# A change to a kernel

A Trainium2 kernel in raw Bass. Each change is traced through the code before it is run; then its result is given, and at the end why.

## The inputs

From the reference program:

~~~python
D_MODEL = 1024
BATCH = 1
SEQ = 512
DEPTH = 2
D_FF = 4 * D_MODEL
EPS = 1e-6
NEG_BIG = -1e30
M_HEADS = 4
M_DIM = D_MODEL // 16
M_WIDTH = M_HEADS * M_DIM
M_CONV = 4
M_CHUNK = 128
A_HEADS = 4
A_DIM = D_MODEL // 16
A_WIDTH = A_HEADS * 2 * A_DIM
ROT_DIM = A_DIM // 4
ROPE_THETA = 500000.0
Q_BLOCK = 128
H_HEADS = 4
H_DK = D_MODEL // 16
H_DV = D_MODEL // 16
H_WIDTH = H_HEADS * H_DV
H_CHUNK = 64
D_MIX = M_WIDTH + A_WIDTH + H_WIDTH
M_COLS = 4 * M_WIDTH + 2 * M_HEADS
A_COLS = 3 * A_WIDTH
H_COLS = 4 * H_WIDTH
D_IN = M_COLS + A_COLS + H_COLS
N_A_LAYERS = DEPTH // 2
N_B_LAYERS = DEPTH - N_A_LAYERS
D_FF_2 = ((8 * D_MODEL // 3 + 255) // 256) * 256
N_FFN_PER_LAYER = 2
POOL_WINDOWS = (2, 4, 8, 16)
POOL_GROUPS = len(POOL_WINDOWS)
POOL_GROUP_DIM = D_MODEL // POOL_GROUPS
ATTN_GROUPS = ((128, 1), (512, 4), (2048, 16))
N_ATTN_GROUPS = len(ATTN_GROUPS)
HEAD_DIM = 64
HEADS_PER_GROUP = D_MODEL // (2 * HEAD_DIM)
O_WIDTH = HEADS_PER_GROUP * HEAD_DIM
def setup_inputs(seed=0):
    out = dict(first_inputs(seed))
    for name, value in second_inputs(seed + 1).items():
        if name != "x":
            out[name + "_2"] = value
    return out
def setup_inputs(seed=0):
    import zlib
    import numpy as np
    out = dict(_drawn_inputs(seed))
    spreads = {}
    factors = {'mlstm_norm_g': 22.603,
     'diff_q_norm_g': 4.649,
     'diff_k_norm_g': 4.394,
     'diff_subln_g': 4.06,
     'hgrn_lb_param': 2.904,
     'hgrn_norm_g': 24.03,
     'kv_norm_gain_2': 61.357,
     'norm2_g': 2.84,
     'pool_scale_2': 23.56,
     'norm_gain_2': 4.376}
    for name, (base, spread) in spreads.items():
        noise = np.random.default_rng([zlib.crc32(name.encode()), seed]).standard_normal(out[name].shape)
        drawn = base * np.exp(spread * noise) if base else spread * noise
        out[name] = __import__('jax').numpy.asarray(drawn.astype(out[name].dtype))
    for name, factor in factors.items():
        out[name] = (out[name] * factor).astype(out[name].dtype)
    return out
~~~

## The kernel

This version passes the check below. Parts that the changes do not touch are left out, as marked.

~~~python
import math
from collections import namedtuple
import numpy as np
import concourse.bass as bass
from concourse import mybir
F32 = mybir.dt.float32
F32R = mybir.dt.float32r
BF16 = mybir.dt.bfloat16
U8 = mybir.dt.uint8
I32 = mybir.dt.int32
ALU = mybir.AluOpType
ACT = mybir.ActivationFunctionType
AX = mybir.AxisListType
P = 128
D = 1024
T = 512
DEPTH = 2
KC = D // P
HD = 64
# ... lines 20 to 27 left out
POOL_WINDOWS = (2, 4, 8, 16)
LEVELS = (1, 2, 4, 8, 16, 32, 64)
# ... lines 30 to 41 left out
def constants():
    c = np.zeros((P, N_CONST, P), np.float32)
    k, q = np.arange(P)[None, :], np.arange(P)[:, None]
    c[:, C_IDENT] = np.eye(P)
    c[:, C_BLOCK] = (k // HD) == (q // HD)
    c[:, C_CAUSAL] = np.where(k <= q, 0, NEG)
    c[:, C_PAST] = np.where(k >= q, 0, NEG)
    c[:, C_CAUSAL4] = np.where((k <= q) & (k % 4 == q % 4), 0, NEG)
    c[:, C_LATER] = np.where(q > k, -NEG, 0)
    for m, half, width in ((C_ROT_A, 8, 16), (C_ROT_B, 32, 64)):
        for p in range(P):
            r = p % HD
            if r < half:
                c[p + half, m, p] = -1
            elif r < width:
                c[p - half, m, p] = 1
# ... lines 58 to 67 stand in the diff
    p = np.arange(P)
    freq = inv_b[p % 32][:, None].astype(np.float32)
    ang = np.arange(T, dtype=np.float32)[None, :] * inv_a[:, None]
    rot = np.zeros((P, 2, T), np.float32)
    turned = p % HD < 2 * half
    rot[:, 0] = np.where(turned[:, None], np.cos(ang)[p % half], 1)
    rot[:, 1] = np.where(turned[:, None], np.sin(ang)[p % half], 0)
    t = np.arange(T)
    inv_count = np.stack([1.0 / np.minimum(t + 1, w) for w in POOL_WINDOWS]).astype(np.float32)
    level = np.zeros((P, len(LEVELS), P), np.float32)
    s, u = np.arange(P)[:, None], np.arange(P)[None, :]
    for n, b in enumerate(LEVELS):
        level[:, n] = (s // (2 * b) == u // (2 * b)) & (s // b % 2 == 0) & (u // b % 2 == 1)
    wsel = np.zeros((56, 4, 4, P), np.float32)
    for i in range(4):
        for g in range(3):
# ... lines 84 to 90 stand in the diff
X_AT = RING_AT + 6 * SLOT * 4
XH_AT = X_AT + KC * TILE
XL_AT = XH_AT + KC * TILE
BIG_AT = XL_AT + KC * TILE
SMALL_AT = BIG_AT + 44 * TILE
END = 229344
Phase = namedtuple("Phase", "name first count nk tiles evac norm")
def phases():
# ... lines 99 to 132 left out
    at, before, last, base = [], [], {}, 4
# ... lines 134 to 148 left out
    def tick(self, *event, by=1):
        self.n += by
        if event:
            self.values[(self.name, event)] = self.n
        return self.handle
# ... lines 154 to 163 left out
    def wait_ge(self, signal, value):
        if self.counting:
            return
        if self.through.get(signal.name, 0) < value:
            self.through[signal.name] = value
            self.e.wait_ge(signal.handle, value)
# ... lines 170 to 207 left out
class Kernel:
    def __init__(self, nc, dram):
        self.nc, self.dram, self.values, self.signals = nc, dram, {}, []
        at = nc.alloc_sbuf_tensor_at
        self.raw = [at(f"raw{s}", [P, SLOT], F32, offset=RING_AT + s * SLOT * 4) for s in range(2)]
        self.whi = [at(f"whi{s}", [P, SLOT], F32R, offset=RING_AT + (2 + s) * SLOT * 4) for s in range(2)]
        self.wlo = [at(f"wlo{s}", [P, SLOT], F32R, offset=RING_AT + (4 + s) * SLOT * 4) for s in range(2)]
        self.x = at("x", [P, KC, T], F32, offset=X_AT)
        self.xh = at("xh", [P, KC, T], F32R, offset=XH_AT)
        self.xl = at("xl", [P, KC, T], F32R, offset=XL_AT)
        self.scr = at("scr", [P, 2 * KC, T], F32, offset=XH_AT)
        self.u = at("u", [P, U_TILES, T], F32, offset=BIG_AT)
        self.mh = at("mh", [P, KC, T], F32R, offset=BIG_AT + 28 * TILE)
        self.ml = at("ml", [P, KC, T], F32R, offset=BIG_AT + 36 * TILE)
        self.spare = at("spare", [P, 2 * KC, T], F32, offset=BIG_AT + 28 * TILE)
        self.ah = at("ah", [P, 16, T], F32R, offset=BIG_AT)
        self.al = at("al", [P, 16, T], F32R, offset=BIG_AT + 16 * TILE)
        self.al2 = at("al2", [P, 12, T], F32R, offset=BIG_AT + 12 * TILE)
        self.f_own = at("f", [P, KC, T], F32, offset=BIG_AT + 26 * TILE)
        self.qkv = at("qkv", [P, 36, T], F32, offset=BIG_AT)
        self.oh = at("oh", [P, 4, T], F32R, offset=BIG_AT + 36 * TILE)
# ... lines 229 to 241 stand in the diff
        self.gate_b = self.keep("gate_b", [4, 4], F32)
        self.lb = self.keep("lb", [P, 8], F32)
        self.tiny = self.keep("tiny", [P, 64], F32)
        assert self.small <= END, self.small - END
        self.bank = [nc.alloc_psum_tensor(f"bank{i}", [P, T], F32) for i in range(8)]
        self.x_landed, self.parameters = self.new_signal("x_landed"), self.new_signal("parameters_landed")
        self.raw_landed = [self.new_signal("raw_landed0"), self.new_signal("raw_landed1")]
# ... lines 249 to 258 left out
        self.d_pe, self.d_v, self.d_a = self.new_signal("diff_product"), self.new_signal("diff_vector"), self.new_signal("diff_curve")
# ... lines 260 to 268 left out
    def keep(self, name, shape, dtype):
        size = math.prod(shape[1:]) * {U8: 1, BF16: 2}.get(dtype, 4)
        t = self.nc.alloc_sbuf_tensor_at(name, shape, dtype, offset=self.small)
        self.small += -(-size // 32) * 32
        return t
# ... lines 274 to 281 left out
    def mm(self, out, lhsT, rhs, start=True, stop=True):
        return self.pe.e.matmul(out, lhsT, rhs, start=start, stop=stop, skip_group_check=True)
# ... lines 284 to 513 left out
    def dve_dense(self, name):
# ... lines 515 to 518 left out
        for j in range(ph.count):
# ... lines 520 to 540 left out
            for t in range(tiles):
                self.v.wait_ge(self.tile_done, self.tile_done[(u, t) if ph.tiles else u])
                read = self.tile_read.tick(u, t)
# ... lines 544 to 546 left out
    def dve_tile(self, ph, j, t, bank, read):
        v, name, evac, u = self.v, ph.name, ph.evac, ph.first + j
        jj, key = j * ph.tiles + t, (u, t)
        if evac == "gates":
            self.dve_rs()
            v.e.tensor_tensor(self.spare[0:4, 13, :], bank[0:4, :], self.rs[0:4, :], ALU.mult)
            v.e.tensor_tensor(self.spare[0:4, 14, :], bank[32:36, :], self.rs[0:4, :], ALU.mult).then_inc(read, 1)
        elif evac in ("scaled", "keys", "values", "queries", "pooled"):
            self.dve_rs()
            v.e.tensor_tensor(self.evacuated(name, j, t), bank[:], self.rs[:], ALU.mult).then_inc(read, 1)
            if evac == "pooled":
                self.dve_pooled(ph, j, t)
        elif evac in ("residual", "residual_last"):
            x = self.x[:, jj, :]
            v.e.tensor_tensor(x, bank[:], x, ALU.add).then_inc(read, 1)
            if evac == "residual_last":
                self.dve_square(key, jj)
                v.wait_ge(self.part_a, self.part_a["hi", u, t])
                v.e.scalar_tensor_tensor(self.xl[:, jj, :], x, self.gain(SPLIT_GAIN[name], jj), self.xh[:, jj, :].bitcast(F32),
                                         ALU.mult, ALU.subtract).then_inc(self.part_v.tick(CONSUMER[name], jj), 1)
        elif evac == "relu":
            self.dve_rs()
            v.e.scalar_tensor_tensor(self.ta[t][:], bank[:], 0.0, self.rs[:], ALU.max, ALU.mult).then_inc(read, 1)
            v.wait_ge(self.part_a, self.part_a["hi", u, t])
            v.e.tensor_tensor(self.al[:, jj, :], self.tb[t][:], self.ah[:, jj, :].bitcast(F32),
                              ALU.subtract).then_inc(self.part_v.tick(CONSUMER[name], jj), 1)
        elif evac == "swiglu":
# ... lines 574 to 577 left out
            v.e.tensor_tensor(r[:], bank[:], self.rs[:], ALU.mult).then_inc(read, 1)
            if t == 1:
                v.wait_ge(self.tile_read, self.tile_read[u, 1])
                v.wait_ge(self.part_a, self.part_a["silu", u])
                v.e.tensor_tensor(r[:], r[:], self.tb[0][:], ALU.mult).then_inc(self.part_v.tick("gated", u), 1)
                v.wait_ge(self.part_v, self.part_v["gated", u])
                v.wait_ge(self.part_a, self.part_a["hi", u])
                v.e.tensor_tensor(self.al2[:, j, :], r[:], self.ah[:, j, :].bitcast(F32),
                                  ALU.subtract).then_inc(self.part_v.tick(CONSUMER[name], j), 1)
        elif evac == "grouped":
# ... lines 588 to 590 left out
            v.e.tensor_scalar(self.ta[t][:], bank[:], self.gain(R_POOL, jj), None, ALU.mult).then_inc(read, 1)
            v.wait_ge(self.part_a, self.part_a["hi", u, t])
            v.wait_ge(self.tile_read, self.tile_read[u, t])
            v.e.tensor_tensor(self.xl[:, jj, :], self.ta[t][:], self.xh[:, jj, :].bitcast(F32),
                              ALU.subtract).then_inc(self.part_v.tick(CONSUMER[name], jj), 1)
        else:
            dst = self.f(name)[:, jj, :]
            if evac.startswith("f_add"):
                v.e.tensor_tensor(dst, bank[:], dst, ALU.add).then_inc(read, 1)
            else:
                v.e.tensor_copy(dst, bank[:]).then_inc(read, 1)
# ... lines 602 to 605 left out
    def dve_square(self, key, jj):
# ... lines 607 to 609 left out
        v.e.tensor_tensor(self.sqacc[:], self.sqacc[:], self.tb[1][:], ALU.add).then_inc(self.part_v.tick("added", *key), 1)
# ... lines 611 to 613 left out
    def dve_pooled(self, ph, j, t):
# ... lines 615 to 622 left out
        while w < POOL_WINDOWS[j]:
            dst = s[n % 2]
            v.e.tensor_copy(dst[:, 0:w], src[:, 0:w])
            v.e.tensor_tensor(dst[:, w:T], src[:, w:T], src[:, 0:T - w], ALU.add).then_inc(self.part_v.tick(), 1)
# ... lines 627 to 631 left out
        v.wait_ge(self.counts, self.counts["all"])
        v.e.tensor_tensor(dst, src, self.u[:, 14 + j, :], ALU.mult).then_inc(self.part_v.tick(), 1)
        v.wait_ge(self.part_v, self.part_v.n)
        v.e.tensor_tensor(dst, dst, own, ALU.subtract).then_inc(self.part_v.tick("window", u, t), 1)
        v.wait_ge(self.part_v, self.part_v.n)
        v.wait_ge(self.part_a, self.part_a["hi", u, t])
        v.e.tensor_tensor(self.ml[:, 2 * j + t, :], dst, self.mh[:, 2 * j + t, :].bitcast(F32),
                          ALU.subtract).then_inc(self.part_v.tick("pool_group", 2 * j + t), 1)
    def act_norm(self):
        a, n = self.a, self.norms
        a.wait_ge(self.norm_v, self.norm_v["mean", n])
        a.e.activation(self.tiny[:, 4:8], self.tiny[:, 0:4], ACT.Sqrt).then_inc(self.norm_a.tick("root", n), 1)
        self.norms += 1
    def act_dense(self, name):
        ph = PHASES[name]
        for j in range(ph.count):
            u = ph.first + j
            self.act_hi(u + 1)
# ... lines 650 to 655 stand in the diff
                self.act_hi(u + 2)
            for t in range(ph.tiles):
                self.act_tile(ph, j, t)
            self.unit = u + 1
    def act_tile(self, ph, j, t):
        a, name, evac, u = self.a, ph.name, ph.evac, ph.first + j
        jj = j * ph.tiles + t
        if name.startswith("in_ah") and j < 4:
            l = int(name[5])
            if j:
                a.wait_ge(self.d_pe, self.d_pe["sums", l, j - 1])
            a.wait_ge(self.d_v, self.d_v["turn", l, j, t])
            a.e.activation(self.turn_parts()[3][t], self.bank[FIRST_BANK[u] + t][:], ACT.Square).then_inc(self.d_a.tick("square", l, j, t), 1)
        elif evac == "residual_last":
# ... lines 670 to 672 left out
            a.e.activation(self.xh[:, jj, :], x, ACT.Copy, scale=self.gain(SPLIT_GAIN[name], jj)).then_inc(self.part_a.tick("hi", u, t), 1)
        elif evac in ("f_last", "f_add_last"):
# ... lines 675 to 678 left out
        elif evac == "relu":
# ... lines 680 to 682 left out
            a.e.activation(self.tb[t][:], self.ta[t][:], ACT.Square).then_inc(self.part_a.tick("square", u, t), 1)
            a.wait_ge(self.part_a, self.part_a["square", u, t])
            a.e.activation(self.ah[:, jj, :], self.tb[t][:], ACT.Copy).then_inc(self.part_a.tick("hi", u, t), 1)
        elif evac == "swiglu":
            if t == 0:
# ... lines 688 to 690 left out
                a.e.activation(self.tb[0][:], self.ta[0][:], ACT.Silu).then_inc(self.part_a.tick("silu", u), 1)
            else:
                a.wait_ge(self.part_v, self.part_v["gated", u])
                a.e.activation(self.ah[:, j, :], self.ta[1][:], ACT.Copy).then_inc(self.part_a.tick("hi", u), 1)
        elif evac == "pooled":
            n = len(bin(POOL_WINDOWS[j])) - 3
            a.wait_ge(self.part_v, self.part_v["window", u, t])
            a.e.activation(self.mh[:, 2 * j + t, :], self.u[:, 8 + 2 * t + n % 2, :], ACT.Copy).then_inc(self.part_a.tick("hi", u, t), 1)
        elif evac == "grouped":
            a.wait_ge(self.tile_read, self.tile_read[u, t])
            a.e.activation(self.xh[:, jj, :], self.ta[t][:], ACT.Copy).then_inc(self.part_a.tick("hi", u, t), 1)
        elif evac in ("keys", "values") and t == 0 and u > PHASES["k"].first:
            self.act_spill(2 * (u - 1 - PHASES["k"].first))
        elif evac == "queries" and t == 0:
            for tile in (2 * j, 12 + 2 * j):
                a.e.dma_start(self.qkv[:, 12 + tile:14 + tile, :],
                              self.dram["kv"][tile:tile + 2].rearrange("j p t -> p j t")).then_inc(self.reloaded[j].tick("all", by=16), 16)
    def act_square(self, src, u, t, jj):
# ... lines 709 to 711 left out
        a.e.activation(self.tb[1][:], src, ACT.Square).then_inc(self.part_a.tick("square", u, t), 1)
    def act_spill(self, tile):
        a = self.a
        a.wait_ge(self.tile_read, self.tile_read[PHASES["k"].first + tile // 2])
        a.e.dma_start(self.dram["kv"][tile:tile + 2].rearrange("j p t -> p j t"),
                      self.qkv[:, tile:tile + 2, :]).then_inc(self.spilled.tick("all", by=16), 16)
# ... lines 718 to 735 left out
    def dve_add_square(self, n, j):
# ... lines 737 to 742 left out
        v.e.tensor_tensor(self.sqacc[:], self.sqacc[:], self.tb[j % 2][:], ALU.add).then_inc(self.part_v.tick("x added", n, j), 1)
    def dve_low(self, n, j, gain, consumer):
# ... lines 745 to 747 left out
        v.e.scalar_tensor_tensor(self.xl[:, j, :], self.x[:, j, :], self.gain(gain, j), self.xh[:, j, :].bitcast(F32),
                                 ALU.mult, ALU.subtract).then_inc(self.part_v.tick(consumer, j), 1)
    def act_post_norm(self, gain, next_gain):
        a, n = self.a, self.norms
        self.act_norm()
        for j in range(KC):
# ... lines 754 to 757 left out
            a.e.activation(self.xh[:, j, :], x, ACT.Copy, scale=self.gain(next_gain, j)).then_inc(self.part_a.tick("x hi", n, j), 1)
            if j == 0:
                a.e.activation(self.sqacc[:], x, ACT.Square).then_inc(self.part_a.tick("x square", n, j), 1)
            else:
                if j > 2:
                    a.wait_ge(self.part_v, self.part_v["x added", n, j - 2])
                a.e.activation(self.tb[j % 2][:], x, ACT.Square).then_inc(self.part_a.tick("x square", n, j), 1)
    def sp_start(self):
        sp, d = self.sp, self.dram
        rows = self.u[:, 26, 0:2 * P].rearrange("p (a n) -> p a n", a=2)
        def load(dst, src):
            sp.e.dma_start(dst, src).then_inc(self.parameters.tick("all", by=16), 16)
# ... lines 770 to 775 left out
        for at, src in ((R_NORM1, long(d["norm1_g"])), (R_NORM2, long(d["norm2_g"])),
                        (R_GAIN2, d["norm_gain_2"].rearrange("l g (c p) -> (l g c) p", p=P))):
            load(rows[at:at + src.shape[0], 0, :], src)
        for at, src in ((R_KV, d["kv_norm_gain_2"].rearrange("(c p) -> c p", p=P)), (R_POOL, long(d["pool_scale_2"])),
                        (R_CONV, d["mlstm_conv_w"].rearrange("l k (c p) -> (l k c) p", p=P)),
                        (R_LB, long(d["hgrn_lb_param"])), (R_SUB, d["diff_subln_g"])):
            load(rows[at - P:at - P + src.shape[0], 1, :], src)
        for at, name in ((R_MN, "mlstm_norm_g"), (R_QN, "diff_q_norm_g"), (R_KN, "diff_k_norm_g"), (R_HN, "hgrn_norm_g")):
# ... lines 784 to 789 left out
    def pe_start(self):
        pe, bank = self.pe, self.bank[5]
        rows, n = self.u[:, 26, 0:2 * P].rearrange("p (a n) -> p a n", a=2), N_ROWS - P
        pe.wait_ge(self.parameters, self.parameters["all"])
# ... lines 794 to 796 left out
        for j in range(KC):
            bank = self.bank[4 + j % 4]
            if j == 1:
                pe.wait_ge(self.start_v, self.start_v["cols"])
# ... lines 801 to 805 left out
    def dve_start(self):
# ... lines 807 to 809 left out
        v.e.tensor_copy(self.cols[:], self.bank[5][:, 0:N_ROWS]).then_inc(self.start_v.tick("cols"), 1)
        v.wait_ge(self.parameters, self.parameters["all"])
# ... lines 812 to 815 left out
        v.wait_ge(self.start_v, self.start_v["cols"])
# ... lines 817 to 820 left out
        v.e.tensor_scalar(self.cols[:, R_QN:R_QN + 2], self.cols[:, R_QN:R_QN + 2], HD ** -0.5, None,
# ... lines 822 to 828 left out
        self.dve_start_low(KC - 1)
    def dve_start_low(self, j):
        v = self.v
        v.wait_ge(self.part_a, self.part_a["start hi", j])
        v.wait_ge(self.start_v, self.start_v["x", j])
        v.e.scalar_tensor_tensor(self.xl[:, j, :], self.x[:, j, :], self.gain(R_NORM1, j), self.xh[:, j, :].bitcast(F32),
                                 ALU.mult, ALU.subtract).then_inc(self.part_v.tick("in_m0", j), 1)
    def act_start(self):
# ... lines 837 to 842 stand in the diff
            a.e.activation(self.xh[:, j, :], x, ACT.Copy, scale=self.gain(R_NORM1, j)).then_inc(self.part_a.tick("start hi", j), 1)
            if j >= 2:
                a.wait_ge(self.part_g, self.part_g["start", j - 2])
            a.e.activation(self.tb[j % 2][:], x, ACT.Square).then_inc(self.part_a.tick("start square", j), 1)
    def pool_start(self):
        g = self.g
        g.wait_ge(self.start_v, self.start_v["cleared"])
        for j in range(KC):
# ... lines 851 to 853 left out
            g.e.tensor_tensor(self.sqacc[:], self.sqacc[:], self.tb[j % 2][:], ALU.add).then_inc(self.part_g.tick("start", j), 1)
# ... lines 855 to 865 left out
    def act_store(self):
        a = self.a
        for j in range(KC):
            a.wait_ge(self.out_pe, self.out_pe[j])
            a.e.activation(self.xt()[:, :, j * P:j * P + P], self.bank[4 + j % 2][:].rearrange("p (b t) -> p b t", b=NB),
                           ACT.Copy).then_inc(self.out_a.tick(j), 1)
    def sp_store(self):
        sp = self.sp
        for j in range(KC):
            sp.wait_ge(self.out_a, self.out_a[j])
            sp.e.dma_start(self.dram["out"][0].rearrange("(b p) d -> p b d", p=P)[:, :, j * P:j * P + P],
                           self.xt()[:, :, j * P:j * P + P]).then_inc(self.stored.tick("all", by=16), 16)
        sp.wait_ge(self.stored, self.stored.n)
    def act_rstd(self, s, tag, tiles, squares):
# ... lines 880 to 893 left out
        cols = squares[0][:, 0:NB * 2 * len(tiles)]
        a.e.activation(cols, cols, ACT.Sqrt).then_inc(a_sig.tick(*tag, "roots"), 1)
# ... lines 896 to 898 left out
    def pe_rstd(self, s, tag, tiles, squares, rows, bank):
        pe, n, w = self.pe, len(squares), 2 * len(tiles)
        v_sig, pe_sig, a_sig = s
        ps, cols = self.bank[bank], squares[0][:, 0:NB * 2 * len(tiles)]
# ... lines 903 to 923 left out
    def dve_rstd(self, s, tag, tiles, squares, rows, bank):
        v, n, w = self.v, len(squares), 2 * len(tiles)
        v_sig, pe_sig, a_sig = s
        ps, cols = self.bank[bank], squares[0][:, 0:NB * 2 * len(tiles)]
# ... lines 928 to 931 left out
        v.e.tensor_copy(rows[0:w, :], ps[0:w, :]).then_inc(v_sig.tick(*tag, "sums"), 1)
# ... lines 933 to 935 left out
        v.e.tensor_scalar(cols, ps[:, 0:NB * w], 1.0 / HD, EPS, ALU.mult, ALU.add).then_inc(v_sig.tick(*tag, "means"), 1)
# ... lines 937 to 939 left out
        v.e.reciprocal(cols, cols).then_inc(v_sig.tick(*tag, "inverses"), 1)
# ... lines 941 to 943 left out
        v.e.tensor_copy(rows[0:w, :], ps[0:w, :]).then_inc(v_sig.tick(*tag, "rstd"), 1)
# ... lines 945 to 952 left out
        return t.rearrange("p (b d) -> p b d", b=NB)
    def pe_mlstm(self, l):
        pe, done, v, a = self.pe, self.m_pe, self.m_v, self.m_a
        s_bank, row_bank, *sum_banks = [self.bank[b] for b in (4, 5, 6, 7)]
        sp, weights, enb, den, rows = self.mlstm_parts()
        r0, r1, r2 = [self.spare[0:4, k, :] for k in (13, 14, 15)]
        hot = self.tb[1][0:4, :].rearrange("p (h n) -> p h n", h=4)
# ... lines 960 to 965 stand in the diff
        last.then_inc(done.tick("source", l), 1)
        yield
        for _ in range(4):
            yield
        def weigh(h):
            if h == 0:
                pe.wait_ge(v, v["columns", l])
            elif h == 2:
# ... lines 974 to 977 left out
            self.mm(row_bank[:], hot[:, h, :], r1).then_inc(done.tick("top", l, h), 1)
# ... lines 979 to 991 left out
        for i in range(2):
# ... lines 993 to 995 left out
            pe.wait_ge(a, a["below", l, 0] if i else a["weights", l, 0])
# ... lines 997 to 1000 left out
            for e in range(2):
# ... lines 1002 to 1007 left out
                for b in range(NB):
# ... lines 1009 to 1016 left out
                    pe.wait_ge(v, v["weighted", l, h, b])
                    for j in range(b + 1):
                        src = wt[:, j, b * P:b * P + P]
                        first, final = b == 0 and j == 0, b == NB - 1 and j == b
                        last = self.mm(sum_banks[e][:, b * P:b * P + P], vt[e][:, j * P:j * P + P], src, first, final)
                    last.then_inc(done.tick("sums", l, h, b), 1)
                    next(ahead, None)
# ... lines 1024 to 1030 stand in the diff
        pe.wait_ge(a, a["below", l, 1])
        yield from self.pe_rstd((v, done, a), ("norm", l), [self.u[:, MV + i, :] for i in range(2)],
# ... lines 1033 to 1039 stand in the diff
        s_bank, row_bank, *sum_banks = [self.bank[b] for b in (4, 5, 6, 7)]
        sp, weights, enb, den, rows = self.mlstm_parts()
        md = sp(12)
        r0, r1, r2 = [self.spare[0:4, k, :] for k in (13, 14, 15)]
        ones, hot = self.tb[0][0:4, :], self.tb[1][0:4, :].rearrange("p (h n) -> p h n", h=4)
        acol = self.tiny[:, 16:32]
        yield from self.projected(f"gates{l}", 0)
        v.e.memset(ones, 1.0)
        v.e.memset(self.by_block(sp(8))[:, :, HD:P], 1.0)
        v.e.memset(self.by_block(sp(9))[:, :, 0:HD], 1.0).then_inc(done.tick("ones", l), 1)
# ... lines 1050 to 1056 left out
        v.e.scalar_tensor_tensor(r2, r1, -1.0, r1, ALU.mult, ALU.max).then_inc(done.tick("forget size", l), 1)
# ... lines 1058 to 1061 left out
        v.e.scalar_tensor_tensor(r1, r1, 0.0, r2, ALU.min, ALU.subtract).then_inc(done.tick(), 1)
        v.wait_ge(done, done.n)
        v.e.tensor_tensor_scan(r2, ones, r1, 0.0, ALU.mult, ALU.add).then_inc(done.tick(), 1)
        v.wait_ge(done, done.n)
        v.e.tensor_tensor(r0, r0, r2, ALU.subtract).then_inc(done.tick("source", l), 1)
# ... lines 1067 to 1069 left out
        v.e.tensor_tensor(r2, r2, r1, ALU.add).then_inc(done.tick("below", l), 1)
# ... lines 1071 to 1073 left out
        v.e.tensor_copy(acol, row_bank[:, 0:16]).then_inc(done.tick("columns", l), 1)
# ... lines 1075 to 1125 left out
        for i in range(2):
            yield
            v.wait_ge(pe, pe["rstd", l, i])
            self.dve_into_mix(done, a, i, self.u[:, MV + i, :], self.gain(R_MN, l), self.bank[4 + i], self.u[:, MO + i, :], ("mixed", l, i))
    def act_mlstm(self, l):
        a, done, pe, v = self.a, self.m_a, self.m_pe, self.m_v
        s_bank, row_bank, *sum_banks = [self.bank[b] for b in (4, 5, 6, 7)]
        sp, weights, enb, den, rows = self.mlstm_parts()
        md, r2 = sp(12), self.spare[0:4, 15, :]
# ... lines 1135 to 1138 left out
        a.e.activation(r2, r2, ACT.Exp, scale=-1.0).then_inc(done.tick("exp", l), 1)
        yield
        a.wait_ge(done, done["exp", l])
        a.e.activation(r2, r2, ACT.Ln, bias=1.0).then_inc(done.tick("log", l), 1)
# ... lines 1143 to 1219 left out
    def act_tables(self, l):
        a, done, v, t = self.a, self.d_a, self.d_v, self.tiny
# ... lines 1222 to 1229 left out
        a.e.dma_start(self.u[:, HQ:HQ + 2, :].rearrange("p a t -> p (a t)"), self.dram["rot"]).then_inc(self.d_landed.tick("rot", l, by=16), 16)
        a.e.dma_start(vectors, self.dram["diff_lambda"][l:l + 1].rearrange("l a n -> l (a n)").to_broadcast([P, 4 * HD])
                      ).then_inc(self.d_landed.tick("all", l, by=16), 16)
# ... lines 1233 to 1236 left out
    def dve_tables(self, l):
        v, done, a, t = self.v, self.d_v, self.d_a, self.tiny
# ... lines 1239 to 1243 left out
        v.wait_ge(self.d_landed, self.d_landed["all", l])
# ... lines 1245 to 1254 left out
        v.e.tensor_tensor(t[:, 36:37], t[:, 35:36], t[:, 34:35], ALU.subtract).then_inc(done.tick(), 1)
# ... lines 1256 to 1260 left out
        v, done, u = self.v, self.d_v, PHASES[f"in_ah{l}"].first + j
# ... lines 1262 to 1269 left out
    def pe_partner(self, l, j):
        pe, u = self.pe, PHASES[f"in_ah{l}"].first + j
        part = self.turn_parts()[2]
        for t in range(2):
            pe.wait_ge(self.d_a, self.d_a["square", l, j, t])
            self.mm(self.bank[FIRST_BANK[u] + t][:], self.c(C_ROT_A), part[t]).then_inc(self.d_pe.tick("partner", l, j, t), 1)
    def dve_partner(self, l, j):
        v, done, u = self.v, self.d_v, PHASES[f"in_ah{l}"].first + j
        v.wait_ge(done, done["turn", l, j, 1])
        for t, signal in ((0, done.tick("turned", l, j)), (1, done.tick("second turned", l, j) if j == 3 else self.tile_read.tick(u, 1))):
            tile = self.u[:, AQ + 2 * j + t, :]
            v.wait_ge(self.d_pe, self.d_pe["partner", l, j, t])
            v.e.tensor_tensor(tile, self.bank[FIRST_BANK[u] + t][:], tile, ALU.add).then_inc(signal, 1)
    def pe_head_sums(self, l, j):
        pe, u = self.pe, PHASES[f"in_ah{l}"].first + j
        square = self.turn_parts()[3]
        pe.wait_ge(self.d_v, self.d_v["turned", l, j])
# ... lines 1287 to 1289 left out
        last.then_inc(self.d_pe.tick("sums", l, j), 1)
    def dve_head_sums(self, l, j):
        v, done, u = self.v, self.d_v, PHASES[f"in_ah{l}"].first + j
        bank, rows = self.bank[FIRST_BANK[u]], self.diff_parts()[1][0:16, :]
        v.wait_ge(self.d_pe, self.d_pe["sums", l, j])
        read = self.tile_read.tick(u, 0)
        if j < 3:
            self.tile_read.tick(u, by=0)
        if j == 0:
            v.e.tensor_copy(rows, bank[0:16, :]).then_inc(read, 1)
        else:
            v.e.tensor_tensor(rows, bank[0:16, :], rows, ALU.add).then_inc(read, 1)
# ... lines 1302 to 1306 left out
    def head_norm_parts(self, l):
        u = PHASES[f"in_ah{l}"].first + 3
        return self.bank[FIRST_BANK[u] + 1], self.diff_parts()[1], self.turn_parts()[3][0][:, 0:NB * 16], u
    def pe_head_columns(self, l):
        pe, v = self.pe, self.d_v
        ps, rows, cols, u = self.head_norm_parts(l)
        pe.wait_ge(v, v["second turned", l, 3])
        pe.wait_ge(v, v["sums", l])
        for b in range(NB):
            last = pe.e.transpose(ps[:, 16 * b:16 * b + 16], rows[0:16, b * P:b * P + P], self.const[0:16, C_IDENT, 0:16])
        last.then_inc(self.d_pe.tick("columns", l), 1)
    def dve_head_means(self, l):
        v = self.v
        ps, rows, cols, u = self.head_norm_parts(l)
        v.wait_ge(self.d_pe, self.d_pe["columns", l])
        v.e.tensor_scalar(cols, ps[:, 0:NB * 16], 1.0 / HD, EPS, ALU.mult, ALU.add).then_inc(self.d_v.tick("means", l), 1)
    def act_head_roots(self, l):
        a = self.a
        ps, rows, cols, u = self.head_norm_parts(l)
        a.wait_ge(self.d_v, self.d_v["means", l])
        a.e.activation(cols, cols, ACT.Sqrt).then_inc(self.d_a.tick("roots", l), 1)
    def dve_head_inverses(self, l):
        v = self.v
# ... lines 1330 to 1335 stand in the diff
        pe.wait_ge(self.d_v, self.d_v["inverses", l])
        for b in range(NB):
            last = pe.e.transpose(ps[0:16, b * P:b * P + P], cols[:, 16 * b:16 * b + 16], self.c(C_IDENT))
        last.then_inc(self.d_pe.tick("rows", l), 1)
    def dve_head_rows(self, l):
        v = self.v
        ps, rows, cols, u = self.head_norm_parts(l)
# ... lines 1343 to 1349 stand in the diff
        at, p0, p1 = bufs[3 * n:3 * n + 3]
        s_banks, o_bank = [self.bank[b] for b in banks[0:2]], self.bank[banks[2]]
        st = self.tiny[:, 40 + 8 * n:48 + 8 * n]
        pe.wait_ge(self.tile_read, self.tile_read[PHASES[f"in_ah{l}"].first + (5 if n else 9)])
        pe.wait_ge(self.tile_read, self.tile_read[PHASES[f"in_ah{l}"].first + 3])
        pe.wait_ge(self.d_v, self.d_v["lambda", l])
        pe.wait_ge(self.m_v, self.m_v["mixed", l, 1])
        for h in (n, n + 2):
            q_rot, k_rot, vt = [self.u[:, first + h, :] for first in (AQ, AK, AV)]
# ... lines 1359 to 1365 stand in the diff
            for b in range(NB):
                last = pe.e.transpose(o_bank[:, b * P:b * P + P], vt[:, b * P:b * P + P], self.c(C_IDENT))
            last.then_inc(done.tick("tokens", l, h), 1)
            yield
            for qb in range(NB):
                w = (qb + 1) * P
                pe.wait_ge(v, v["scaled", l, h, 1])
                if qb:
                    pe.wait_ge(a, a["turned", l, h, qb - 1])
                for e, bank in enumerate(s_banks):
                    part = slice(e * HD, e * HD + HD)
                    self.mm(bank[:, 0:w], q_rot[part, qb * P:w], k_rot[part, 0:w], True, False)
                for e, bank in enumerate(s_banks):
                    last = self.mm(bank[:, qb * P:w], self.ident16(), self.mask16(CAUSAL), False, True)
# ... lines 1380 to 1410 left out
    def dve_heads(self, l, n, banks):
        v, done, pe, a = self.v, self.dh_v[n], self.dh_pe[n], self.dh_a[n]
        bufs, rows = self.diff_parts()
        at, p0, p1 = bufs[3 * n:3 * n + 3]
        s_banks, o_bank = [self.bank[b] for b in banks[0:2]], self.bank[banks[2]]
        st, first_sum = self.tiny[:, 40 + 8 * n:48 + 8 * n], self.tiny[:, 56 + 4 * n:60 + 4 * n]
        for h in (n, n + 2):
            q_rot, k_rot = [self.u[:, first + h, :] for first in (AQ, AK)]
            yield
            for k, u in enumerate((q_rot, k_rot)):
                v.wait_ge(pe, pe["rstd", l, h, k])
                v.e.tensor_tensor(u, s_banks[k][:], u, ALU.mult).then_inc(done.tick("scaled", l, h, k), 1)
            yield
            for qb in range(NB):
# ... lines 1425 to 1435 left out
                v.wait_ge(self.d_v, self.d_v["lambda", l])
# ... lines 1437 to 1453 left out
            v.e.scalar_tensor_tensor(col, s_banks[1][:, 0:NB], 1.0 / (2 * HD), square, ALU.mult, ALU.mult).then_inc(done.tick(), 1)
# ... lines 1455 to 1471 left out
    def act_heads(self, l, n, banks):
        a, done, pe, v = self.a, self.dh_a[n], self.dh_pe[n], self.dh_v[n]
        bufs, rows = self.diff_parts()
        at, p0, p1 = bufs[3 * n:3 * n + 3]
        s_banks, o_bank = [self.bank[b] for b in banks[0:2]], self.bank[banks[2]]
        st, first_sum = self.tiny[:, 40 + 8 * n:48 + 8 * n], self.tiny[:, 56 + 4 * n:60 + 4 * n]
        for h in (n, n + 2):
# ... lines 1479 to 1514 left out
            a.e.activation(self.mh[:, 2 + h, :], p0, ACT.Copy).then_inc(done.tick("mixed", l, h), 1)
            yield
    def dve_lower_bounds(self):
        v, done, t, lb = self.v, self.h_v, self.tiny, self.lb
        p = [self.cols[:, R_LB + 2 * l:R_LB + 2 * l + 2] for l in range(DEPTH)]
        def step(instruction):
# ... lines 1521 to 1523 left out
        for l in range(DEPTH):
            v.e.tensor_tensor(t[:, 2 + 2 * l:4 + 2 * l], p[l], t[:, 0:2], ALU.subtract).then_inc(done.tick("bounds"), 1)
# ... lines 1526 to 1540 left out
    def pe_hgrn(self, l, banks):
        pe, done, v, a = self.pe, self.h_pe, self.h_v, self.h_a
        b, dd, z, at, kt, qs, ks, st, keep, rows, out = self.hgrn_parts()
        x_bank, y_bank = both = [self.bank[k] for k in banks]
        pe.wait_ge(self.tile_read, self.tile_read[PHASES[f"in_ah{l}"].first + 9])
        for i in range(2):
# ... lines 1547 to 1567 left out
            for n in range(len(LEVELS)):
                zn = z[n % 2]
                pe.wait_ge(v, v["z", l, i, n])
                pe.wait_ge(v, v["level", l, i, n - 1, 1] if n else v["same", l, i, 1])
                for c in range(NB):
                    for e in range(2):
                        part, blk = slice(e * HD, e * HD + HD), slice(c * P, c * P + P)
                        last = self.mm(both[e][:, blk], zn[part, blk], zn[part, blk], c == 0, c == NB - 1)
                        if c == NB - 1:
                            last.then_inc(done.tick("level", l, i, n, e), 1)
# ... lines 1578 to 1585 left out
            pe.wait_ge(v, v["level", l, i, len(LEVELS) - 1, 0])
# ... lines 1587 to 1590 left out
            pe.wait_ge(v, v["level", l, i, len(LEVELS) - 1, 1])
            pe.wait_ge(a, a["keys", l, i])
            for e in range(2):
                for c in range(NB):
                    blk = slice(c * P, c * P + P)
                    last = self.mm(x_bank[e * HD:e * HD + HD, blk], vt[:, c * P + e * HD:c * P + e * HD + HD], at[e][:, blk], c == 0, False)
            last.then_inc(done.tick("near", l, i), 1)
            for c in range(1, NB):
# ... lines 1599 to 1601 left out
                self.mm(y_bank[:, 0:P], kt[:, before], vt[:, before]).then_inc(done.tick("new", l, i, c), 1)
                yield
                yield
                pe.wait_ge(v, v["state", l, i, c])
                self.mm(x_bank[:, blk], st[:, 0:P], qs[:, blk], False, c == NB - 1).then_inc(done.tick("far", l, i, c), 1)
                yield
            yield
# ... lines 1609 to 1615 stand in the diff
        b, dd, z, at, kt, qs, ks, st, keep, rows, out = self.hgrn_parts()
        x_bank, y_bank = both = [self.bank[k] for k in banks]
        blocks = lambda t: t.rearrange("p (b t) -> p b t", b=NB)
        v.wait_ge(self.tile_done, self.tile_done[PHASES[f"in_ah{l}"].first + 9])
        v.e.memset(keep, 1.0).then_inc(done.tick(), 1)
        v.wait_ge(done, done.n)
        v.e.memset(blocks(keep)[:, :, 0:1], 0.0).then_inc(done.tick("keep", l), 1)
        for i in range(2):
# ... lines 1624 to 1633 left out
            v.wait_ge(done, done["keep", l])
            v.e.tensor_tensor_scan(b, keep, dd, 0.0, ALU.mult, ALU.add).then_inc(done.tick("b", l, i), 1)
# ... lines 1636 to 1643 left out
            def decayed(n):
# ... lines 1645 to 1649 left out
                v.e.tensor_tensor(cut(dd)[:, :, 0, :], r, cut(b)[:, :, 0, :], ALU.subtract).then_inc(done.tick("gap", l, i, n), 1)
# ... lines 1651 to 1654 left out
                if n >= 2:
                    v.wait_ge(pe, pe["level", l, i, n - 2, 1])
# ... lines 1657 to 1661 left out
            for n in range(len(LEVELS)):
# ... lines 1663 to 1666 left out
                for e in range(2):
                    mask = self.level[:, n:n + 1, :].to_broadcast([P, NB, P])
                    v.wait_ge(pe, pe["level", l, i, n, e])
                    v.wait_ge(done, done["level", l, i, n - 1, e] if n else done["same", l, i, e])
                    v.e.copy_predicated(blocks(at[e]), mask, blocks(both[e][:])).then_inc(done.tick("level", l, i, n, e), 1)
# ... lines 1672 to 1676 left out
            v.e.tensor_tensor(blocks(ks), last.to_broadcast([P, NB, P]), blocks(b), ALU.subtract).then_inc(done.tick("gap to end", l, i), 1)
# ... lines 1678 to 1703 left out
        for i in range(2):
            yield
            v.wait_ge(pe, pe["rstd", l, i])
            self.dve_into_mix(done, a, 6 + i, out[i], self.gain(R_HN, l), both[i], self.u[:, HG + i, :], ("mixed", l, i))
    def act_hgrn(self, l, banks):
        a, done, pe, v = self.a, self.h_a, self.h_pe, self.h_v
        b, dd, z, at, kt, qs, ks, st, keep, rows, out = self.hgrn_parts()
        x_bank, y_bank = [self.bank[k] for k in banks]
        blocks = lambda t: t.rearrange("p (b t) -> p b t", b=NB)
        a.wait_ge(self.tile_read, self.tile_read[PHASES[f"in_ah{l}"].first + 9])
# ... lines 1714 to 1781 left out
    def dve_rotary(self):
        v, done = self.v, self.r_v
        cos, sin, t, ang, pos = self.rotary_parts()
        def step(instruction, *event):
# ... lines 1786 to 1818 left out
    def pe_dilated(self, n):
        pe, done, v, a = self.pe, self.b_pe[n], self.b_v[n], self.b_a[n]
        t1, t2, vt, p_bufs, banks, stats = self.dilated_parts(n)
        s_banks, turn_bank, o_bank = [self.bank[b] for b in banks[0:2]], self.bank[banks[2]], self.bank[banks[3]]
# ... lines 1823 to 1900 left out
    def dve_dilated(self, n):
        v, done, pe, a = self.v, self.b_v[n], self.b_pe[n], self.b_a[n]
        t1, t2, vt, p_bufs, banks, stats = self.dilated_parts(n)
        s_banks, turn_bank, o_bank = [self.bank[b] for b in banks[0:2]], self.bank[banks[2]], self.bank[banks[3]]
# ... lines 1905 to 1951 left out
    def act_dilated(self, n):
        a, done, pe, v = self.a, self.b_a[n], self.b_pe[n], self.b_v[n]
        t1, t2, vt, p_bufs, banks, stats = self.dilated_parts(n)
        s_banks, turn_bank = [self.bank[b] for b in banks[0:2]], self.bank[banks[2]]
# ... lines 1956 to 2014 left out
        pe, done, v, a = self.pe, self.w_pe, self.w_v, self.w_a
# ... lines 2016 to 2031 left out
        v, done, pe, a = self.v, self.w_v, self.w_pe, self.w_a
        tops, sums, top, z, w = self.weight_parts()
        rows = self.xl[:, 3, :]
# ... lines 2035 to 2043 left out
        v.e.tensor_tensor(w, top.unsqueeze(2).to_broadcast([P, NB, 3, 8]), tops, ALU.subtract).then_inc(done.tick("below"), 1)
# ... lines 2045 to 2074 left out
        a, done, v = self.a, self.w_a, self.w_v
# ... lines 2076 to 2282 left out
~~~

## The check

Each version is built for the chip and then run in the instruction-level simulator with its race detector on. The run must end, and the outputs must be finite and agree with the reference within bounds. A version can fail by a data race, a semaphore race, a deadlock, NaN or inf, wrong values, a read of memory that it has not written, or a refusal by the build. The simulator fills memory that was never written with NaN and refuses most reads of bytes that still belong to an earlier tile.

## Change 1, to the kernel above

~~~diff
--- before.py
+++ after.py
@@ -58,10 +58,11 @@
     for j in range(8):
         for p in range(P):
             c[p, C_IND, 16 * j + 2 * j + p // HD] = 1
-    sel = np.zeros((16, 8, P), np.float32)
+    sel = np.zeros((48, 8, P), np.float32)
     for j in range(8):
-        sel[2 * j, j, :HD] = 1
-        sel[2 * j + 1, j, HD:] = 1
+        for r in (0, 32):
+            sel[r + 2 * j, j, :HD] = 1
+            sel[r + 2 * j + 1, j, HD:] = 1
     half = 8
     inv_a = (np.float32(500000.0) ** (-np.arange(half, dtype=np.float32) / np.float32(half))).astype(np.float32)
     inv_b = (np.float32(10000.0) ** (-np.arange(0, HD, 2, dtype=np.float32) / np.float32(HD))).astype(np.float32)
@@ -84,7 +85,7 @@
             for e in range(2):
                 for r in (0, 32):
                     wsel[r + 8 * g + 2 * i + e, i, g, e * HD:e * HD + HD] = 1
-    return c.reshape(P, -1), sel.reshape(16, -1), freq, rot.reshape(P, -1), inv_count, level.reshape(P, -1), wsel.reshape(56, -1)
+    return c.reshape(P, -1), sel.reshape(48, -1), freq, rot.reshape(P, -1), inv_count, level.reshape(P, -1), wsel.reshape(56, -1)
 BASE = 16512
 TILE = T * 4
 RING_AT = BASE
@@ -229,13 +230,15 @@
         self.ol = at("ol", [P, 4, T], F32R, offset=BIG_AT + 40 * TILE)
         self.small = SMALL_AT
         self.const = self.keep("const", [P, N_KEPT, P], F32)
-        self.sel = self.keep("sel", [16, 8, P], F32)
+        self.sel16 = at("sel16", [48, 8, P], F32R, offset=self.small)
+        self.sel = self.keep("sel", [48, 8, P], F32)
         self.ones = self.keep("ones", [P, P], F32)
         self.cols = self.keep("cols", [P, N_ROWS], F32)
         self.rs = self.keep("rs", [P, T], F32)
         self.sqacc = self.keep("sqacc", [P, T], F32)
         self.ta = [self.keep(f"ta{i}", [P, T], F32) for i in range(2)]
         self.tb = [self.keep(f"tb{i}", [P, T], F32) for i in range(2)]
+        self.row_pairs = at("row_pairs", [48, T], F32R, offset=self.small - TILE - TILE)
         self.level = self.keep("level", [P, len(LEVELS), P], U8)
         self.half = self.keep("half", [P, 4, P], BF16)
         self.freq = self.keep("freq", [P, 1], F32)
@@ -650,6 +653,8 @@
             for step in range(ph.nk * ph.tiles if ph.tiles else 1):
                 if name.startswith("in_ah") and j == 5 and step == 1:
                     self.act_head_roots(int(name[5]))
+                elif name.startswith("in_ah") and j == 5 and step == 6:
+                    self.act_head_rows(int(name[5]))
                 yield
             if j == 0 and ph.norm:
                 self.act_norm()
@@ -837,6 +842,8 @@
         a = self.a
         a.e.dma_start(self.xt(), self.dram["x"][0].rearrange("(b p) d -> p b d", p=P)).then_inc(self.x_landed.tick("x", by=16), 16)
         self.act_hi(0)
+        a.wait_ge(self.parameters, self.parameters["all"])
+        a.e.activation(self.sel16[:], self.sel[:], ACT.Copy).then_inc(self.d_a.tick("sel"), 1)
         for j in range(KC):
             a.wait_ge(self.start_v, self.start_v["x", j])
             x = self.x[:, j, :]
@@ -960,6 +967,7 @@
         yield from self.projected(f"gates{l}", 0)
         for _ in range(4):
             yield
+        pe.wait_ge(self.d_a, self.d_a["sel"])
         pe.wait_ge(v, v["source", l])
         for b in range(NB):
             last = pe.e.transpose(row_bank[:, 4 * b:4 * b + 4], r0[:, b * P:b * P + P], self.const[0:4, C_IDENT, 0:4])
@@ -1024,7 +1032,7 @@
                     yield
                 run(ahead)
             pe.wait_ge(a, a["weights", l, min(3, 2 * i + 2)])
-            self.mm(row_bank[:], self.sel[0:4, i, :], r2).then_inc(done.tick("below", l, i), 1)
+            self.mm(row_bank[:], self.sel16[0:4, i, :].bitcast(F32), r2).then_inc(done.tick("below", l, i), 1)
             yield
             yield
             yield
@@ -1033,7 +1041,7 @@
                                 [self.ta[0][:], self.ta[1][:]], rows, 5)
         for i in range(2):
             pe.wait_ge(v, v["norm", l, "rstd"])
-            self.mm(self.bank[4 + i][:], self.sel[0:4, i, :], rows[0:4, :]).then_inc(done.tick("rstd", l, i), 1)
+            self.mm(self.bank[4 + i][:], self.sel16[0:4, i, :].bitcast(F32), rows[0:4, :]).then_inc(done.tick("rstd", l, i), 1)
             yield
     def dve_mlstm(self, l):
         v, done, pe, a = self.v, self.m_v, self.m_pe, self.m_a
@@ -1330,6 +1338,13 @@
         ps, rows, cols, u = self.head_norm_parts(l)
         v.wait_ge(self.d_a, self.d_a["roots", l])
         v.e.reciprocal(cols, cols).then_inc(self.d_v.tick("inverses", l), 1)
+        v.e.memset(self.row_pairs[0:32, :].bitcast(F32), 0.0).then_inc(self.d_v.tick("zeros", l), 1)
+    def act_head_rows(self, l):
+        a = self.a
+        ps, rows, cols, u = self.head_norm_parts(l)
+        a.wait_ge(self.d_v, self.d_v["zeros", l])
+        a.wait_ge(self.d_pe, self.d_pe["rows", l])
+        a.e.activation(self.row_pairs[0:16, :], ps[0:16, :], ACT.Copy).then_inc(self.d_a.tick("rows", l), 1)
     def pe_head_rows(self, l):
         pe = self.pe
         ps, rows, cols, u = self.head_norm_parts(l)
@@ -1343,7 +1358,8 @@
         v.wait_ge(self.d_pe, self.d_pe["rows", l])
         read = self.tile_read.tick(u, 1)
         self.tile_read.tick(u, by=0)
-        v.e.tensor_copy(rows[0:16, :], ps[0:16, :]).then_inc(read, 1)
+        v.wait_ge(self.d_a, self.d_a["rows", l])
+        v.e.tensor_tensor(self.row_pairs[32:48, :], ps[0:16, :], self.row_pairs[0:16, :].bitcast(F32), ALU.subtract).then_inc(read, 1)
     def pe_heads(self, l, n, banks):
         pe, done, v, a = self.pe, self.dh_pe[n], self.dh_v[n], self.dh_a[n]
         bufs, rows = self.diff_parts()
@@ -1359,7 +1375,7 @@
             if h > n:
                 pe.wait_ge(v, v["mixed", l, h - 2])
             for k in range(2):
-                self.mm(s_banks[k][:], self.sel[:, 4 * k + h, :], rows[0:16, :]).then_inc(done.tick("rstd", l, h, k), 1)
+                pe.e.matmul(s_banks[k][:], self.sel16[:, 4 * k + h, :], self.row_pairs[:], start=True, stop=True).then_inc(done.tick("rstd", l, h, k), 1)
             yield
             if h > n:
                 pe.wait_ge(a, a["out", l, h - 2])
@@ -1609,7 +1625,7 @@
         yield from self.pe_rstd((v, done, a), ("norm", l), out, [b, dd], rows, banks[0])
         for i in range(2):
             pe.wait_ge(v, v["norm", l, "rstd"])
-            self.mm(both[i][:], self.sel[0:4, i, :], rows[0:4, :]).then_inc(done.tick("rstd", l, i), 1)
+            self.mm(both[i][:], self.sel16[0:4, i, :].bitcast(F32), rows[0:4, :]).then_inc(done.tick("rstd", l, i), 1)
             yield
     def dve_hgrn(self, l, banks):
         v, done, pe, a = self.v, self.h_v, self.h_pe, self.h_a
~~~

### Trace

1. Hunks in the diff's order.
   - `constants`: `sel` grows from [16,8,P] to [48,8,P], with the 16-row pattern at rows 0 and 32 and rows 16 to 31 zero. The reshape follows.
   - `Kernel.__init__`: `sel16` (F32R) is placed at the same offset as `sel`. `row_pairs` [48,T] F32R is placed at `self.small - TILE - TILE`.
   - `act_dense`: a call to `act_head_rows` at unit j == 5, step 6.
   - `act_start`: a wait on `parameters`, a Copy from `sel` to `sel16`, and a tick of `d_a["sel"]`.
   - `pe_mlstm`: a wait on `d_a["sel"]`. Its two selection products read `sel16` bitcast to F32.
   - `dve_head_inverses`: a memset of `row_pairs[0:32]`, tick "zeros".
   - `act_head_rows`: new, writes `row_pairs[0:16]`, tick "rows" on `d_a`.
   - `dve_head_rows`: waits for it and writes `row_pairs[32:48]`.
   - `pe_heads`: an F32R product over 48 rows.
   - `pe_hgrn`: `sel16` bitcast to F32.

2. Space. `keep` sizes by `shape[1:]`, so `sel` still takes 8*128*4 = 4096 bytes per partition. `sel16` and `row_pairs` come from `at` and do not advance `self.small`. The total does not change.

3. Where is `row_pairs`? The calls before it are `ta0`, `ta1`, `tb0`, `tb1`, each T*4 = 2048 bytes = TILE. Two TILEs below `self.small` is the start of `tb0`, so `row_pairs` is exactly partitions 0 to 47 of `tb[0]`.

4. Is the in-place Copy over `sel` safe? ACT first waits `self.parameters["all"]`, the full DMA count. Input and output have one start and equal 4-byte elements, so each element replaces itself. The values are 0 and 1, which rounding leaves alone. The load line of `sel` is left out, as is the declaration of its DRAM tensor; a load of the whole tile would fill all 48 partitions.

5. Can the new wait in `act_start` lock? The x DMA is issued before it, as is `act_hi(0)`. The parameter loads shown are on SP in `sp_start`, with no wait on ACT in the printed lines. PE and DVE wait for the same signal. ACT later waits `start_v["x", j]`, which comes after parameters anyway. No cycle appears.

6. Do all readers of `sel16` follow the Copy? `pe_mlstm` waits `d_a["sel"]` before its products. Are `pe_heads` and `pe_hgrn` covered? `pe_heads` waits `m_v["mixed", l, 1]`, which follows the mLSTM's "rstd" products, after the wait. `pe_hgrn` waits a `tile_read` of in_ah unit 9; besides, reaching it on the same PE stream requires the in_ah units to have run, whose head sums wait on later `d_a` values. `d_a` is incremented by ACT only in the lines shown, the "sel" tick is its first, so any later value contains it.

7. Old bytes under the memset. `tb[0]` holds `ones` at partitions 0 to 3 for the mLSTM scan: `tensor_tensor_scan(r2, ones, r1, ...)` is DVE and its result is waited with `v.wait_ge(done, done.n)`. The printed use of `ones` therefore ends early. `act_start` and `act_post_norm` use `tb[j % 2]` in other phases, and swiglu's `silu` is in the feed-forward. The contents of `diff_parts`, `mlstm_parts` and `hgrn_parts` are left out, so whether another live buffer sits in `tb[0]` cannot be told. If `rows` of `diff_parts` is `tb[0]`, the order still holds: the transposes reading `rows` tick `d_pe["columns"]`, DVE waits it in `dve_head_means`, and the memset follows.

8. Does the memset race with the write of rows 0 to 15? `act_head_rows` waits `d_v["zeros", l]` and `d_pe["rows", l]` before `a.e.activation(self.row_pairs[0:16, :], ps[0:16, :], ...)`. The first orders the SBUF write after the zeros. The second orders the PSUM read after all four transposes. Closed by those two waits.

9. PSUM sharing. ACT reads `ps`; DVE reads it after `v.wait_ge(self.d_a, self.d_a["rows", l])`. The PSUM page of the Trainium skill says two engines touching one bank and quadrant at once collide, reads included; this wait separates them. The bank is released by `then_inc(read, 1)` on the DVE instruction, which comes after ACT's read.

10. Is `tensor_tensor(self.row_pairs[32:48], ps[0:16], row_pairs[0:16], SUBTRACT)` legal? One PSUM input, one SBUF input, both starting at partition 0; the output starts at 32. The hazard described on the VectorE page needs two SBUF inputs in different quadrants, and there is only one SBUF input here. The gates evacuation already moves `bank[32:36, :]` to partitions 0 to 3, so a shift between quadrants is used in this code. 32 is a legal start.

11. Is every byte of the 48-row moving operand written? Rows 0 to 31 by the memset, 0 to 15 again by ACT, 32 to 47 by DVE. Row 16 to 31 are finite zeros against zero rows of `sel`, so no NaN enters the sum.

12. Values. `row_pairs[0:16]` is the rounded rstd and rows 32 to 47 the rest of `ps` after subtraction. Column 4k+h of `sel` picks row 2j and 2j+1 for j = 4k+h: for k=1, h=3, j=7, rows 14, 15 and 46, 47. Sum = high plus low, close to the full fp32 value. The index matches the former product.

13. PE order. `pe_heads` waits `tile_read` of in_ah unit 3, whose last increment is the DVE subtract. DVE had waited for ACT's "rows", which had waited "zeros", so all three writers are finished. For h = n+2 the bytes must survive through the heads; the printed head and hgrn lines never name `tb[0]`, and the left-out parts lists decide the rest. DEPTH // 2 = 1 A layer, so no second pass of these names overwrites a live copy.

14. Could ACT at step 6 lock with PE or DVE? ACT has 8 * 2 = 16 steps in the unit if in_ah has two tiles over KC chunks, so step 6 exists. The chain is ACT roots (step 1), DVE inverses and zeros, PE rows, ACT rows (step 6), DVE rows. The weights of unit 5 are split earlier by `act_hi(u + 1)`, so PE can reach its transposes. The steps at which PE and DVE call their pieces are left out; no cycle shows in the printed waits.

15. Builder rules. Is a memset through `bitcast(F32)` accepted under an F32R operand? The Trainium skill does not say. The values are zeros, exact under any rounding. The bitcast of `sel16[0:4]` to F32 keeps the fp32 products' two operands at one dtype. The 48-row operands both start at partition 0, and the output is one full bank of 512 columns.

16. Weighing. No printed line gives a race, a missing write or a wrong index. The riskiest new access is `row_pairs` laid over `tb[0]` while the mLSTM, heads and hgrn streams interleave; the waits on "columns", "zeros" and "rows" close the visible part. The left-out buffer lists and step numbers, and the F32 memset under an F32R product, remain as risks. The forecast is that the check will pass.

Verdict before the run: it passes the check (chance of passing: 73 in 100).

### Result

The version passed the check. It also gave the right result on a Trainium2 chip.

## Why change 1 passed

A near version read memory that it had not written, or went out of bounds:

~~~text
RuntimeError: Attempt to read data for sbuf tensor sel_72 (id: 29) accessed memory that's potentially conflicting with
  - sel16_71 (line 233, 
~~~

From that version to this one:

~~~diff
--- before.py
+++ after.py
@@ -843,4 +843,6 @@
         a.e.dma_start(self.xt(), self.dram["x"][0].rearrange("(b p) d -> p b d", p=P)).then_inc(self.x_landed.tick("x", by=16), 16)
         self.act_hi(0)
+        a.wait_ge(self.parameters, self.parameters["all"])
+        a.e.activation(self.sel16[:], self.sel[:], ACT.Copy).then_inc(self.d_a.tick("sel"), 1)
         for j in range(KC):
             a.wait_ge(self.start_v, self.start_v["x", j])
@@ -966,4 +968,5 @@
         for _ in range(4):
             yield
+        pe.wait_ge(self.d_a, self.d_a["sel"])
         pe.wait_ge(v, v["source", l])
         for b in range(NB):
@@ -1030,5 +1033,5 @@
                 run(ahead)
             pe.wait_ge(a, a["weights", l, min(3, 2 * i + 2)])
-            self.mm(row_bank[:], self.sel[0:4, i, :], r2).then_inc(done.tick("below", l, i), 1)
+            self.mm(row_bank[:], self.sel16[0:4, i, :].bitcast(F32), r2).then_inc(done.tick("below", l, i), 1)
             yield
             yield
@@ -1039,5 +1042,5 @@
         for i in range(2):
             pe.wait_ge(v, v["norm", l, "rstd"])
-            self.mm(self.bank[4 + i][:], self.sel[0:4, i, :], rows[0:4, :]).then_inc(done.tick("rstd", l, i), 1)
+            self.mm(self.bank[4 + i][:], self.sel16[0:4, i, :].bitcast(F32), rows[0:4, :]).then_inc(done.tick("rstd", l, i), 1)
             yield
     def dve_mlstm(self, l):
@@ -1328,7 +1331,4 @@
     def act_head_roots(self, l):
         a = self.a
-        if l == 0:
-            a.wait_ge(self.parameters, self.parameters["all"])
-            a.e.activation(self.sel16[:], self.sel[:], ACT.Copy).then_inc(self.d_a.tick("sel"), 1)
         ps, rows, cols, u = self.head_norm_parts(l)
         a.wait_ge(self.d_v, self.d_v["means", l])
@@ -1339,5 +1339,5 @@
         v.wait_ge(self.d_a, self.d_a["roots", l])
         v.e.reciprocal(cols, cols).then_inc(self.d_v.tick("inverses", l), 1)
-        v.e.memset(self.tb[0][0:32, :], 0.0).then_inc(self.d_v.tick("zeros", l), 1)
+        v.e.memset(self.row_pairs[0:32, :].bitcast(F32), 0.0).then_inc(self.d_v.tick("zeros", l), 1)
     def act_head_rows(self, l):
         a = self.a
@@ -1626,5 +1626,5 @@
         for i in range(2):
             pe.wait_ge(v, v["norm", l, "rstd"])
-            self.mm(both[i][:], self.sel[0:4, i, :], rows[0:4, :]).then_inc(done.tick("rstd", l, i), 1)
+            self.mm(both[i][:], self.sel16[0:4, i, :].bitcast(F32), rows[0:4, :]).then_inc(done.tick("rstd", l, i), 1)
             yield
     def dve_hgrn(self, l, banks):
~~~

The easiest place to break is `sel16`, laid over `sel` at one offset. The rule comes from the message and the checker's statement: once bytes are written under one tensor's name, and while they still belong to it, most reads of them under the name of another tensor laid over them are refused. After `a.e.activation(self.sel16[:], self.sel[:], ACT.Copy)` the bytes belong to `sel16`.

The near version made that Copy in `act_head_roots` for `l == 0`, while the "below" and "rstd" products of `pe_mlstm` and the "rstd" product of `pe_hgrn` still read `self.sel[0:4, i, :]`. Its message reports a read of `sel_72` in conflict with `sel16_71`. The reading instruction is not named; likely it is one of these later products.

This version copies once in `act_start`, behind `a.wait_ge(self.parameters, self.parameters["all"])`. The products now take `self.sel16[0:4, i, :].bitcast(F32)`, which reads under the owning name. Because they read `sel16`, they must follow the Copy, and `pe.wait_ge(self.d_a, self.d_a["sel"])` stands ahead of those in `pe_mlstm` on PE. The copied values are 0 and 1, so the fp32 products are unchanged.

The trace in hindsight. The forecast was right. Step 6 decided most: it tied `sel16`'s readers to the Copy. No step asked whether a read under `sel` remains after it, which is the near version's fault; step 4 treated the overlay only as bytes.

Step 13 is false in "DEPTH // 2 = 1 A layer, so no second pass". The kernel sets `DEPTH = 2`, makes bounds `for l in range(DEPTH)` and scales two columns `R_QN:R_QN + 2`; the near version's `if l == 0` also implies more layers. A second memset is ordered by `self.d_pe["columns", l]`, since matmuls complete in program order on PE.

Step 6 claims too much in two places. `act_tables` also binds `done` to `self.d_a` and part of its body is left out, so the printed lines cannot show that they hold every increment of `d_a`. The printed PE wait on a later `d_a` value is in `pe_partner`, while the printed wait in `pe_head_sums` is on `d_v`.

Steps 4, 6, 7, 13 and 14 leaned on left-out lines. The pass settles their doubts, and step 15's, for this version.

To carry over. When a second tensor is laid over a live one and filled in place, check that every later read uses the new name and is ordered after the fill.
